# A change to a kernel

A Trainium2 kernel in Tile. Each change is traced through the code before it is run; then its result is given, and at the end why.

## The inputs

From the reference program:

~~~python
D_MODEL = 1024
BATCH = 1
SEQ = 512
DEPTH = 1
GRID_W = 64
CTX_LEN = 256
CONV_CH = 512
CONV_GROUPS = 8
GLA_HEADS = 4
GLA_DK = 64
GLA_DV = 128
GLA_KEY = GLA_HEADS * GLA_DK
GLA_VAL = GLA_HEADS * GLA_DV
GLA_GATE_RANK = 16
GLA_TAU = 16.0
GLA_CHUNK = 16
MIX_WIDTH = CONV_CH + GLA_VAL
OFF_AB = 0
OFF_AC = OFF_AB + CONV_CH
OFF_AX = OFF_AC + CONV_CH
OFF_Q = OFF_AX + CONV_CH
OFF_K = OFF_Q + GLA_KEY
OFF_V = OFF_K + GLA_KEY
OFF_R = OFF_V + GLA_VAL
OFF_GF = OFF_R + GLA_VAL
OFF_GB = OFF_GF + GLA_GATE_RANK
D_PROJ = OFF_GB + GLA_GATE_RANK
N_GROUPS = 4
EXPERTS_PER_GROUP = 4
N_EXPERTS = N_GROUPS * EXPERTS_PER_GROUP
TOP_K_IN_GROUP = 2
D_EXPERT = 512
LN_EPS = 1e-5
RMS_EPS = 1e-6
DEEPNORM_ALPHA = (2.0 * DEPTH) ** 0.25
DEEPNORM_BETA = (8.0 * DEPTH) ** -0.25
kernel_name = "hymba_conv_gla_hmoe_diffusion_layer"
_drawn_inputs = setup_inputs
def setup_inputs(seed: int = 0) -> dict:
    key = jax.random.key(seed)
    ks = jax.random.split(key, 28)
    f32 = jnp.float32
    L, D = DEPTH, D_MODEL
    def nrm(k, shape, s):
        return jax.random.normal(k, shape, f32) * s
    return {
        "x": nrm(ks[0], (BATCH, SEQ, D), 1.0),
        "c": nrm(ks[1], (BATCH, D), 1.0),
        "ctx": nrm(ks[2], (BATCH, CTX_LEN, D), 1.0),
        "c_ctx": nrm(ks[3], (D,), 1.0),
        "ln_in_g": 1.0 + nrm(ks[4], (D,), 0.02),
        "ln_in_b": nrm(ks[5], (D,), 0.02),
        "w_ada": nrm(ks[6], (L, D, 6 * D), D ** -0.5),
        "b_ada": nrm(ks[7], (L, 6 * D), 0.02),
        "w_in": nrm(ks[8], (L, D, D_PROJ), D ** -0.5),
        "conv_w": nrm(ks[9], (L, 3, CONV_CH), 3 ** -0.5),
        "conv_b": nrm(ks[10], (L, CONV_CH), 0.02),
        "gate_w2_fwd": nrm(ks[11], (L, GLA_GATE_RANK, GLA_KEY), GLA_GATE_RANK ** -0.5),
        "gate_b_fwd": nrm(ks[12], (L, GLA_KEY), 0.02),
        "gate_w2_bwd": nrm(ks[13], (L, GLA_GATE_RANK, GLA_KEY), GLA_GATE_RANK ** -0.5),
        "gate_b_bwd": nrm(ks[14], (L, GLA_KEY), 0.02),
        "gla_norm_g": 1.0 + nrm(ks[15], (L, GLA_DV), 0.02),
        "w_out": nrm(ks[16], (L, MIX_WIDTH, D), MIX_WIDTH ** -0.5 * DEEPNORM_BETA),
        "ln1_g": 1.0 + nrm(ks[17], (L, D), 0.02),
        "ln1_b": nrm(ks[18], (L, D), 0.02),
        "router_group_w": nrm(ks[19], (L, D, N_GROUPS), D ** -0.5),
        "router_group_b": nrm(ks[20], (L, N_GROUPS), 0.01),
        "router_expert_w": nrm(ks[21], (L, D, N_EXPERTS), D ** -0.5),
        "router_expert_b": nrm(ks[22], (L, N_EXPERTS), 0.01),
        "expert_w1": nrm(ks[23], (L, N_EXPERTS, D, D_EXPERT), D ** -0.5),
        "expert_w3": nrm(ks[24], (L, N_EXPERTS, D, D_EXPERT), D ** -0.5),
        "expert_w2": nrm(ks[25], (L, N_EXPERTS, D_EXPERT, D), D_EXPERT ** -0.5 * DEEPNORM_BETA),
        "ln2_g": 1.0 + nrm(ks[26], (L, D), 0.02),
        "ln2_b": nrm(ks[27], (L, D), 0.02),
    }
def setup_inputs(seed=0):
    import zlib
    import numpy as np
    out = dict(_drawn_inputs(seed))
    spreads = {}
    factors = {'ctx': 2.789,
     'conv_b': 7.85,
     'gate_b_fwd': 8.0,
     'gate_b_bwd': 8.0,
     'gla_norm_g': 7.885,
     'router_group_b': 23.423,
     'router_expert_b': 22.979,
     'ln2_g': 8.096,
     'ln2_b': 8.78}
    for name, (base, spread) in spreads.items():
        noise = np.random.default_rng([zlib.crc32(name.encode()), seed]).standard_normal(out[name].shape)
        drawn = base * np.exp(spread * noise) if base else spread * noise
        out[name] = jnp.asarray(drawn.astype(out[name].dtype))
    for name, factor in factors.items():
        out[name] = (out[name] * factor).astype(out[name].dtype)
    return out
~~~

## The kernel

This version passes the check below. Parts that the changes do not touch are left out, as marked.

~~~python
import math
from contextlib import ExitStack, contextmanager, nullcontext
import concourse.bass as bass
import concourse.tile as tile
from concourse import mybir
from concourse._compat import with_exitstack
FT = mybir.dt.float32
FR = mybir.dt.float32r
BF = mybir.dt.bfloat16
I32 = mybir.dt.int32
U8 = mybir.dt.uint8
AF = mybir.ActivationFunctionType
OP = mybir.AluOpType
AX = mybir.AxisListType
PSUM = bass.MemoryType.PSUM
P = 128
D = 1024
KC = D // P
T = 512
NT = T // P
CT = 256
NCT = CT // P
GW = 64
NH = 4
DK = 64
DV = 128
C = 64
NCH = T // C
OFF_AB, OFF_AC, OFF_AX, OFF_Q, OFF_K, OFF_V, OFF_R, OFF_GF = 0, 512, 1024, 1536, 1792, 2048, 2560, 3072
DPROJ = 3104
TAU = 16.0
LN_EPS = 1e-5
RMS_EPS = 1e-6
ALPHA = 2.0 ** 0.25
NE, NG, EG = 16, 4, 4
# ... lines 36 to 42 stand in the diff
PR_TOK = 500
STEPS = ["s0 F h0 s1 F y0 h1 s2 F y1 h2 s3 F y2 h3 F y3 F".split()]
WARM0, WARM1, WARM2, WARM4 = 28, 8, 10, 38
def dview(ap, off, pat):
    return bass.AP(tensor=ap.tensor, offset=ap.offset + off, ap=pat)
@with_exitstack
def layer(ctx: ExitStack, tc: tile.TileContext, a, out, dbg=None):
    nc = tc.nc
    V, S, G, PE = nc.vector, nc.scalar, nc.gpsimd, nc.tensor
    const = ctx.enter_context(tc.tile_pool(name="const", bufs=1))
    drp = ctx.enter_context(tc.tile_pool(name="drp", bufs=1, space=bass.MemoryType.DRAM))
    psx = ExitStack()
    ps = psx.enter_context(tc.tile_pool(name="ps", bufs=1, space=PSUM))
    wsp = ctx.enter_context(tc.tile_pool(name="wsp", bufs=1))
    rt = ctx.enter_context(tc.tile_pool(name="rt", bufs=1))
    ph1 = ExitStack()
    sb = ph1.enter_context(tc.tile_pool(name="sb", bufs=1))
    def pmm(w=512, name="mm"):
        return ps.tile([P, w], FT, name=name, tag="mm", bufs=2)
# ... lines 62 to 67 left out
    def p8(shape, dt, name):
        return sb.tile(shape, dt, name=name, tag="p8", bufs=5)
    def h8(shape, dt, name):
        return wsp.tile(shape, dt, name=name, tag="h8", bufs=4)
    def q4(shape, dt, name):
        return sb.tile(shape, dt, name=name, tag="q4", bufs=1)
    def m8(shape, dt, name):
        return wsp.tile(shape, dt, name=name, tag="mw", bufs=2)
    def e8(shape, dt, name):
        return wsp.tile(shape, dt, name=name, tag="ew", bufs=2)
    def gated(ins, dep):
        tc.add_manual_dep(ins.ins, dep.ins.name, mybir.DependencyInfo(mybir.DependencyClass.Sync,
                                                                      mybir.DependencyReason.DATA))
    @contextmanager
    def in_order(*engines, dma=False):
# ... lines 83 to 85 left out
        for e in engines:
            prev = None
            for i in bb.instructions[n0:]:
                if i.engine != e.engine or ("DMA" in type(i).__name__) != dma:
                    continue
                if prev is not None:
# ... lines 92 to 96 left out
    def t2(shape, dt, name):
        return sb.tile(shape, dt, name=name, tag="t2", bufs=4)
    def u2(shape, dt, name):
        return sb.tile(shape, dt, name=name, tag="u2", bufs=2)
    def raw8(shape, name="raw"):
        return wsp.tile(shape, FT, name=name, tag="raw", bufs=4)
    def halves(shape, dt, name, pool=p8):
        n = shape[1] // 2
        parts = [pool([shape[0], n] + shape[2:], dt, f"{name}{i}") for i in range(2)]
        return [parts[k // n][:, k % n] for k in range(2 * n)]
    def mm(o, lhsT, rhs, prio=0, **kw):
        if not prio:
            return PE.matmul(o, lhsT, rhs, **kw)
        with tc.high_priority(prio):
            return PE.matmul(o, lhsT, rhs, **kw)
    def transpose4(pool_tile, srcs, prio=0):
        for j, s in enumerate(srcs):
            if prio:
                with tc.high_priority(prio):
                    PE.transpose(pool_tile[:, j * P:(j + 1) * P], s, ident)
            else:
                PE.transpose(pool_tile[:, j * P:(j + 1) * P], s, ident)
    def warm(n, bank=None):
        o = (bank or pbg)()
        for _ in range(n):
            PE.transpose(o[:, :P], ident, ident)
    class Bank:
        def __init__(self, prio=0):
            self.first, self.prio = None, prio
        def mm(self, o, lhsT, rhs):
            kw = dict(start=self.first is None, stop=False, skip_group_check=True)
            if self.first is None:
                self.first = mm(o, lhsT, rhs, self.prio, **kw)
                return
            with tc.issue_after(self.first.ins):
                mm(o, lhsT, rhs, self.prio, **kw)
    start = ExitStack()
    start.enter_context(in_order(PE, V, S))
    xz = halves([P, NT, D], FT, "xz", m8)
    for i in range(NT):
        nc.sync.dma_start(xz[i], a["x"][0, i * P:(i + 1) * P, :])
    vecs = [t2([P, P], FT, "vecs") for _ in range(2)]
    for v in vecs:
        V.memset(v, 0.0)
    jp = t2([P, P], I32, "jp")
    G.iota(jp, pattern=[[1, P]], base=0, channel_multiplier=-1)
    ident = const.tile([P, P], FT)
    V.tensor_scalar(ident, jp, 0.0, None, op0=OP.is_equal)
# ... lines 145 to 162 left out
    vload(V1B, 8, a["ln1_b"][0])
    sel = sb.tile([P, 32], FT, name="sel")
    V.tensor_reduce(sel, ident.rearrange("p (j q) -> p q j", q=32), axis=AX.X, op=OP.add)
# ... lines 166 to 172 left out
    def ada_load(c0, hf, tile8=None):
# ... lines 174 to 180 left out
    def ada_mm(pa, r, half, prio, q=0, last=True):
# ... lines 182 to 192 left out
        for q, (c0, hf) in enumerate(parts):
# ... lines 194 to 218 left out
        V.tensor_scalar(dst, src, eps, None, op0=OP.add)
        pows.append(G.tensor_tensor(dst, dst, nhalf[:, :dst.shape[1]], op=OP.pow))
    def ln_finish(pool, st, name, keep=False):
        mv = pool.tile([P, 4], FT, name=name + "mv", tag="mvk" if keep else "mv", bufs=4)
        V.bn_aggr(mv[:, 0:2], st)
        rstd_of(mv[:, 2:3], mv[:, 1:2], LN_EPS)
        if not keep:
            ln_bias(mv)
        return mv
    def ln_bias(mv):
        V.scalar_tensor_tensor(mv[:, 3:4], mv[:, 0:1], -1.0, mv[:, 2:3], op0=OP.mult, op1=OP.mult)
    def ln_bn(pool, src, name):
        st = pool.tile([P, 2, 6], FT, name=name + "st", tag="bn", bufs=4)
# ... lines 232 to 239 left out
        S.activation(dst, src, AF.Identity, bias=mv[:, 3:4], scale=mv[:, 2:3])
# ... lines 241 to 265 left out
    def x_transpose(i):
        for h in range(2):
            pt = ptp()
# ... lines 269 to 287 left out
                hi = wsp.tile([P, step, w], FR, name="whi", tag="whi", bufs=4)
                lo = wsp.tile([P, step, w], FR, name="wlo", tag="wlo", bufs=4)
# ... lines 290 to 306 left out
        mm(o, lh, rh, start=first, stop=False)
        mm(o, lh, rl, start=False, stop=False)
        mm(o, ll, rh, start=False, stop=last)
# ... lines 310 to 319 left out
    def dup(dst, src, h0, scale):
        for j in range(2):
            for half in range(2):
                S.activation(dst[half * DK:(half + 1) * DK, h0 + j, :], src[j * DK:(j + 1) * DK, :], AF.Copy,
                             scale=scale)
# ... lines 325 to 334 left out
    pa = [pgl(), pgl()]
# ... lines 336 to 357 left out
    V.tensor_scalar(tri, jp, 0.0, None, op0=OP.is_gt)
    onepi = sb.tile([P, P], FT, name="onepi")
    V.tensor_scalar(onepi, ident, 1.0, None, op0=OP.add)
# ... lines 361 to 368 left out
        V.scalar_tensor_tensor(w_, jp, 0.0, blk, op0=op_, op1=OP.mult)
# ... lines 370 to 386 left out
        for part in range(3):
# ... lines 388 to 393 left out
    pa = [pgl(), pbg()]
# ... lines 395 to 431 left out
    for i in range(NCT):
        with tc.issue_after(ends[V]):
            mv = ln_stats(sb, cz[:, i, :], "c")
        affine(cz[:, i, :], cz[:, i, :], mv)
    zcT_ = m8([P, KC, CT], FT, "zcT")
    for k2 in range(0, KC, 2):
        pt = ptp()
# ... lines 439 to 485 left out
        S.activation(m, pz, AF.Identity, bias=vcol[:, VGB + h:VGB + h + 1])
# ... lines 487 to 491 left out
        V.scalar_tensor_tensor(m, m, 0.0, e, op0=OP.min, op1=OP.subtract)
# ... lines 493 to 516 left out
        exps.append(S.activation(ep, d, AF.Exp, scale=1.0 / TAU))
        exps.append(S.activation(d, d, AF.Exp, scale=-1.0 / TAU))
        V.tensor_tensor(qst[:, h, :], qst[:, h, :], ep, op=OP.mult)
        V.tensor_tensor(kst[:, h, :], kst[:, h, :], d, op=OP.mult)
    for h in range(NH):
        g = logsig_cum(lowC, h, CT, ones_c)
        last = sb.tile([P, 1], FT, name="clast", tag="clast", bufs=2)
        V.tensor_scalar(last[0:DK], g[0:DK, CT - 1:CT], 1.0 / TAU, None, op0=OP.mult)
        V.tensor_scalar(last[DK:P], g[DK:P, 0:1], 1.0 / TAU, None, op0=OP.mult)
        exps.append(S.activation(g, g, AF.Exp, bias=last, scale=-1.0 / TAU))
# ... lines 527 to 536 left out
    for i in range(NCT):
        pt = ptp()
        transpose4(pt, [kcs[:, h, i * P:(i + 1) * P] for h in range(NH)])
        S.copy(kcT[:, i].rearrange("p h d -> p (h d)"), pt)
    st = halves([P, NCH, NH, DV], FT, "st", lambda *z: (m8 if z[2] == "st1" else p8)(*z))
# ... lines 542 to 552 left out
    for i in range(NT):
        pt = ptp()
# ... lines 555 to 585 left out
    def conv(half):
        us, ys = [], []
        if half == 0:
            yl = [sb.tile([P, T], FR, name="yl0", tag=f"low{T}", bufs=1), t2([P, T], FR, "yl0")]
        else:
            y8 = q4([P, 2, T], FR, "yl1")
            yl = [y8[:, 0], y8[:, 1]]
# ... lines 593 to 629 left out
    for _ in conv(0):
# ... lines 631 to 639 left out
    def brow(t, ap1d):
        return nc.sync.dma_start(t, dview(ap1d, 0, [[0, P], [1, D]]))
# ... lines 642 to 663 left out
    def heads(i):
        A, qh = Aq[i]
        po = pgl(512, "po")
# ... lines 667 to 675 left out
        V.tensor_tensor(sq, ov, ov, op=OP.mult)
        ss = sb.tile([P, NH], FT, name="ss", tag="ss", bufs=4)
        V.tensor_reduce(ss, sq, axis=AX.X, op=OP.add)
# ... lines 679 to 684 left out
    def y_out(i):
        ov, tsl = ovs[i], slice(i * P, (i + 1) * P)
        pt = ptp()
# ... lines 688 to 702 left out
    for _ in rest:
# ... lines 704 to 713 left out
    S.activation(l1ga, l1ga, AF.Copy, scale=ALPHA)
# ... lines 715 to 721 left out
    for q, w_ in enumerate((wa, wr)):
        V.tensor_reduce(wsum[:, q], w_[:, :, :20].rearrange("p k c -> p c k"), axis=AX.X, op=OP.add)
    pw = pbg()[:, :40].rearrange("p (q c) -> p q c", q=2)
    mm(pw, onesf, wsum, start=True, stop=True)
# ... lines 726 to 729 left out
    tokd = drp.tile([T + P, D], FT, name="tokd")
    yd = drp.tile([T + P, D], FT, name="yd")
    zero = t2([P, 512], FT, "zero")
    V.memset(zero, 0.0)
    for h in range(2):
        S.dma_start(tokd[T:T + P, h * 512:(h + 1) * 512], zero)
        S.dma_start(yd[T:T + P, h * 512:(h + 1) * 512], zero)
    lg = sb.tile([P, NT, 20], FT, name="lg")
    st1 = sb.tile([P, NT, 3, 6], FT, name="st1")
    plg = [pgl(512, "plg") for _ in range(2)]
    def wout(i, W, q, c0, w):
        sl, wsl = slice(c0, c0 + w), slice(c0 % 512, c0 % 512 + w)
# ... lines 742 to 745 left out
        V.scalar_tensor_tensor(x1[i][:, sl], x1[i][:, sl], ALPHA, t, op0=OP.mult, op1=OP.add)
        V.bn_stats(st1[:, i, q, :], x1[i][:, sl])
    def logits(i, c0, w):
        pt = ptp()
        transpose4(pt, [x1[i][:, c0 + k * P:c0 + (k + 1) * P] for k in range(w // P)])
        xT = t2([P, 4, P], FT, "xT")
        S.copy(xT[:, :w // P].rearrange("p k t -> p (k t)"), pt[:, :w])
        def partial():
            for k in range(c0 // P, (c0 + w) // P):
                j = k % 4
                mm(plg[k // 4][32 * j:32 * (j + 1), i * P:(i + 1) * P], wa[:, k, :], xT[:, k - c0 // P, :],
                   start=True, stop=True)
        return partial
    def norm(i):
        mv = ln_finish(sb, st1[:, i, :3 if i == NT - 1 else 2], "x1")
        lt = sb.tile([P, 20], FT, name="lt", tag="lt", bufs=2)
        V.scalar_tensor_tensor(lt, wsum[:, 0], mv[:, 3:4], wsum[:, 1], op0=OP.mult, op1=OP.add)
        pl = pbg()[:, :32]
        for h in range(2):
            ls = sb.tile([P, P], FT, name="ls", tag="as", bufs=2)
            lsc = S.copy(ls, plg[h][:, i * P:(i + 1) * P])
            mm(pl, ls, sel, PR_TOK, start=h == 0, stop=h == 1)
        lastl = V.scalar_tensor_tensor(lg[:, i, :], pl[:, :20], mv[:, 2:3], lt,
                                       op0=OP.mult, op1=OP.add)
        with tc.issue_after(lsc.ins):
            affine_act(x1[i], x1[i], mv)
        S.dma_start(tokd[i * P:(i + 1) * P, :], x1[i])
        for h in range(2 if i < NT - 2 else 0):
            xg = wsp.tile([P, 512], FT, name="xg", tag="xg", bufs=2)
            cs = slice(h * 512, (h + 1) * 512)
            G.tensor_tensor(xg, x1[i][:, cs], l1ga[:, cs], op=OP.mult)
            nc.sync.dma_start(yd[i * P:(i + 1) * P, cs], xg)
# ... lines 778 to 781 left out
    for n_ in range(len(steps) + 1):
        if n_ < len(steps):
            i, c0, w, q = steps[n_]
            if i == 0:
                W = [None] * KC, [None] * KC
                for kh in (1, 0):
                    r = raw8([P, 4, 512])
                    nc.sync.dma_start(r, dview(a["w_out"], kh * 512 * D + c0, [[D, P], [P * D, 4], [1, 512]]))
# ... lines 790 to 794 left out
            wout(i, W, q, c0, w)
        if n_ > 0:
            i, c0, w, q = steps[n_ - 1]
            lgq.append((logits(i, c0, w), i, q))
        while len(lgq) > (1 if n_ < len(steps) else 0):
# ... lines 800 to 803 left out
    PIECES = [("expert_w1", 0), ("expert_w3", 0), ("expert_w1", 1), ("expert_w3", 1),
              ("expert_w2", 0), ("expert_w2", 1)]
    def piece_src(nm, ev, h):
        src = a[nm][0, ev:ev + 1] if isinstance(ev, int) else a[nm][0, bass.ds(ev, 1)]
        n = src.shape[1] // 2
# ... lines 809 to 811 left out
    wts = {NE + s: [] for s in range(NS)}
    ring = 0
    def ring_tile(shape):
        nonlocal ring
        tag = RING[ring % len(RING)]
        ring += 1
        return raw8(shape) if tag == "raw" else (e8 if tag == "ew" else h8 if tag == "h8" else m8)(shape, FT, "ew")
    def load_piece(e, ev, n):
        nm, h = PIECES[n]
        r = ring_tile([P, 2, 1024] if nm == "expert_w2" else [P, 4, 512])
        d = nc.sync.dma_start(r, piece_src(nm, ev, h))
        wts[e].append(r)
        return d
    def load_first(n):
        while ring < n:
            load_piece(NE + ring // 6, ring // 6, ring % 6)
    load_first(10)
    def rtile(shape, name, dt=FT):
        return rt.tile(shape, dt, name=name)
    NC1 = NE + NS
    w4 = rtile([P, 4], "w4")
    G.iota(w4, pattern=[[-1, 4]], base=4, channel_multiplier=0, allow_small_or_imprecise_dtypes=True)
    i16 = rtile([P, NE], "i16")
# ... lines 835 to 848 stand in the diff
            V.memset(part[R][q * (P // R):(q + 1) * (P // R)], float(q))
    repeat = {}
    for R in (2, 4):
        n = P // R
        t_ = rt.tile([P, R, n], FT, name=f"rep{R}")
        for q in range(R):
            pr = slice(q * n, (q + 1) * n)
            G.tensor_copy(t_[pr], ident[pr, None, pr].to_broadcast([n, R, n]))
        repeat[R] = t_.rearrange("s q i -> s (q i)")
    dum = rtile([P, 2], "dum")
    V.tensor_scalar(dum[:, 0:1], pcol, float(T), None, op0=OP.add)
    V.tensor_scalar(dum[:, 1:2], dum[:, 0:1], -1.0, None, op0=OP.mult)
# ... lines 861 to 863 left out
    NA = 6
    aux = rtile([P, NT, NC1, NA], "aux", BF)
    V.tensor_copy(aux[:, :, :, 0], pcol[:, :, None].to_broadcast([P, NT, NC1]))
    for i in range(NT):
        V.memset(aux[:, i, :, 1], float(i * P))
    V.memset(aux[:, :, :, 2], 1.0)
    def b3(x, n):
        return x[:, :, None].to_broadcast([P, NT, n])
    def argmax1(l, name):
        mx = rtile([P, NT], name + "m")
        V.tensor_reduce(mx, l, axis=AX.X, op=OP.max)
        e = rtile([P, NT, 4], name + "e")
        V.tensor_tensor(e, l, b3(mx, 4), op=OP.is_ge)
        V.tensor_tensor(e, e, w4[:, None, :].to_broadcast([P, NT, 4]), op=OP.mult)
        m2 = rtile([P, NT], name + "k")
        V.tensor_reduce(m2, e, axis=AX.X, op=OP.max)
        V.tensor_tensor(e, e, b3(m2, 4), op=OP.is_equal)
# ... lines 881 to 883 left out
    V.tensor_tensor(sx, lg[:, :, 0:4], b3(gm, 4), op=OP.subtract)
# ... lines 885 to 889 left out
    V.tensor_reduce(sl4, selg.rearrange("p n g j -> p n j g"), axis=AX.X, op=OP.add)
# ... lines 891 to 895 left out
    V.tensor_tensor(dw, m2, m1, op=OP.subtract)
# ... lines 897 to 899 left out
    for c_, o_ in enumerate((o1, o2)):
# ... lines 901 to 903 left out
        oc.append(t.rearrange("p n g j -> p n (g j)"))
    mm_ = rtile([P, NT, NE], "mmb", BF)
    V.tensor_tensor(mm_, oc[0], oc[1], op=OP.add)
# ... lines 907 to 909 left out
    for i in range(NT):
        grp.mm(pp[:, i * NE:(i + 1) * NE], tri, mm_[:, i, :])
        for i2 in range(i):
            grp.mm(pp[:, i * NE:(i + 1) * NE], onb, mm_[:, i2, :])
    for i in range(NT):
        grp.mm(pp[:, NT * NE:(NT + 1) * NE], onb, mm_[:, i, :])
    warm(WARM1)
    pg = rtile([P, NT], "pg")
    V.tensor_reduce(pg, sx, axis=AX.X, op=OP.add)
    V.reciprocal(pg, pg)
    dn = rtile([P, NT], "dn")
    V.tensor_scalar(dn, dw, 1.0, None, op0=OP.add)
    V.reciprocal(dn, dn)
    wc = [rtile([P, NT], "wc0"), rtile([P, NT], "wc1")]
    V.tensor_tensor(wc[0], dn, pg, op=OP.mult)
    V.tensor_tensor(wc[1], wc[0], dw, op=OP.mult)
# ... lines 926 to 928 left out
    V.tensor_tensor(cnt, pp[:, NT * NE:(NT + 1) * NE], e0c, op=OP.subtract)
    V.tensor_scalar(cnt, cnt, 0.0, None, op0=OP.max)
    posr = rtile([P, NT, NC1], "posr")
    wgt = rtile([P, NT, NC1], "wgt")
    tw = rtile([P, NT, NS], "tw")
    V.tensor_tensor(posr[:, :, NE:], pos[:, :, :NS], mm_[:, :, :NS], op=OP.mult)
# ... lines 935 to 938 left out
    def weight_parts(cs, n):
        w, t = wgt[:, :, cs], tt_[:, :, :n]
        V.tensor_copy(aux[:, :, cs, 3], w)
        V.tensor_tensor(t, w, aux[:, :, cs, 3], op=OP.subtract)
        V.tensor_copy(aux[:, :, cs, 4], t)
        V.tensor_tensor(aux[:, :, cs, 5], t, aux[:, :, cs, 4], op=OP.subtract)
    weight_parts(slice(NE, NC1), NS)
    ph1.close()
    psx.close()
    ps2 = ctx.enter_context(tc.tile_pool(name="ps2", bufs=1, space=PSUM))
    mo = ctx.enter_context(tc.tile_pool(name="mo", bufs=1))
    def pt_(name="pt"):
        return ps2.tile([P, 512], FT, name=name, tag="t", bufs=2)
    def pb_(name="pb"):
# ... lines 953 to 963 stand in the diff
    def scatter(o, idx, R):
        G.indirect_dma_start(out=yd.rearrange("t (r w) -> (t r) w", r=R),
                             out_offset=bass.IndirectOffsetOnAxis(ap=idx[:, :1], axis=0),
                             in_=o, in_offset=None, compute_op=OP.add)
    def low_of(lo, src, hi):
        lows.append(V.tensor_tensor(lo, src, hi.bitcast(FT), op=OP.subtract))
    def hl_tiles(n, name):
        return [mo.tile([P, n, P], FR, name=name + x, tag=name + x, bufs=2) for x in "hl"]
    g2x = {}
    class Group:
        def __init__(self, oh, auxj, blocks):
            self.oh, self.auxj = oh, auxj
            self.n = sum(P // R for R, _ in blocks)
            self.blocks = [(Block if R == 1 else SmallBlock)(self, R, o) for R, o in blocks]
        def slots(self):
            n = self.n
            pa = pt_("psl")
            for i in range(NT):
                mm(pa[:n, :NA], self.oh[:, i, :n], self.auxj(i), start=i == 0, stop=i == NT - 1)
            sa = mo.tile([P, 8], FT, name="sa", tag="sa", bufs=8)[:n]
            V.tensor_copy(sa[:, :NA], pa[:n, :NA])
            V.scalar_tensor_tensor(sa[:, 0:1], sa[:, 2:3], dum[:n, 1:2], sa[:, 0:1], op0=OP.mult, op1=OP.add)
            idx = mo.tile([P, 1], I32, name="idx", tag="idx", bufs=8)[:n]
            V.tensor_scalar(idx, sa[:, 0:1], sa[:, 1:2], dum[:n, 0:1], op0=OP.add, op1=OP.add)
            self.g = gxs[ngx[0] % len(gxs)][:n]
            ngx[0] += 1
            kw = dict(bounds_check=T - 1, oob_is_err=False) if ngx[0] > NS else {}
            self.last = G.indirect_dma_start(out=self.g, out_offset=None, in_=tokd,
                                             in_offset=bass.IndirectOffsetOnAxis(ap=idx[:, :1], axis=0), **kw)
            V.tensor_scalar(sa[:, 6:7], sa[:, 3:4], sa[:, 4:5], sa[:, 5:6], op0=OP.add, op1=OP.add)
            self.w = sa[:, 6:7]
            self.idx = idx
            if self.n < P or self.blocks[0].R > 1:
                V.tensor_scalar(sa[:, 7:8], sa[:, 0:1], sa[:, 1:2], dum[:n, 0:1], op0=OP.add, op1=OP.add)
                self.sa = sa
# ... lines 999 to 1001 left out
        def load(self):
# ... lines 1003 to 1006 left out
            else:
                self.xt = mo.tile([P, KC, FIRST], FT, name="xt", tag="xt", bufs=2)
            for hf in range(2):
                pt = pt_()
                gh = self.g[:, hf * 512:(hf + 1) * 512]
                for c in range(4):
                    PE.transpose(pt[:, c * n:(c + 1) * n], gh[:, c * P:(c + 1) * P], ident[:n, :n])
                v = pt[:, :4 * n].rearrange("p (c n) -> p c n", c=4)
                ks = slice(4 * hf, 4 * hf + 4)
                if big:
                    hi, lo = self.X
                    for c in range(4):
# ... lines 1019 to 1021 left out
                        else:
                            S.activation(v[:, c], v[:, c], AF.Identity, bias=B, scale=A)
                    S.copy(hi[:, ks], v)
# ... lines 1025 to 1031 left out
    class Block:
# ... lines 1033 to 1036 left out
        def start(self):
            self.H = [pb_(), pb_()]
# ... lines 1039 to 1043 left out
        def gate(self):
            self.A = hi, lo = hl_tiles(4, "A")
            s_ = mo.tile([P, 512], FT, name="s", tag="s", bufs=2)
            for q in range(2):
                cs = slice(q * 256, (q + 1) * 256)
                S.activation(s_[:, cs], self.H[0][:, cs], AF.Silu)
                V.scalar_tensor_tensor(s_[:, cs], self.H[1][:, cs], self.group.w, s_[:, cs], op0=OP.mult, op1=OP.mult)
                pt = pt_()
                transpose4(pt, [s_[:, q * 256 + o * P:q * 256 + (o + 1) * P] for o in range(2)])
                v = pt[:, :2 * P].rearrange("p (k t) -> p k t", k=2)
                fs = slice(2 * q, 2 * q + 2)
                S.copy(hi[:, fs], v)
                low_of(lo[:, fs], v, hi[:, fs])
        def outputs(self, q, W):
            ah, al = self.A
            if q == 0:
                self.os = [pb_() for n in range(2)]
            for f in (2 * q, 2 * q + 1):
                h_, l_ = W[0][f % 2], W[1][f % 2]
# ... lines 1063 to 1069 stand in the diff
                ns = slice(n * 512, (n + 1) * 512)
                V.tensor_tensor(ob[:, ns], os_[n], g2b[:, ns], op=OP.mult)
            scatter(ob, self.group.idx, 1)
    class SmallBlock:
        def __init__(self, group, R, o):
            self.group, self.R, self.n, self.o = group, R, P // R, o
        def table(self):
            R, n = self.R, self.n
            pr = slice(self.o, self.o + n)
            pa = pt_("ptb")
            mm(pa[:, :2], repeat[R][pr], self.group.sa[pr, 6:8], start=True, stop=True)
            self.w = mo.tile([P, 1], FT, name="wt", tag="wt", bufs=6)
            V.tensor_copy(self.w, pa[:, 0:1])
            self.idx = mo.tile([P, 1], I32, name="idx", tag="idx4", bufs=6)
            V.tensor_scalar(self.idx, pa[:, 1:2], float(R), part[R], op0=OP.mult, op1=OP.add)
        def start(self):
            self.ph = pb_()
        def products(self, c, wts):
# ... lines 1088 to 1090 left out
            for k in range(4):
                for q in range(R):
                    wi, part_ = divmod(q, gw)
                    mm(self.ph[q * n:(q + 1) * n, :w], self.group.xt[:, 4 * c + k, self.o:self.o + n],
                       wts[2 * c + wi][:, k, part_ * w:(part_ + 1) * w],
                       start=c == 0 and k == 0, stop=c == 1 and k == 3)
        def gate(self):
# ... lines 1098 to 1100 left out
            self.at = mo.tile([P, 4, n], FT, name="at", tag="at", bufs=2)
            hs = mo.tile([P, 512], FT, name="hs", tag="s", bufs=2)
            S.copy(hs[:, :m * P], self.ph[:, :m * P])
            sg = mo.tile([P, 4, n], FT, name="sg", tag="sg", bufs=1)
            pt = pt_()
            transpose4(pt, [hs[:, c * P:(c + 1) * P] for c in range(m)])
            v = pt[:, :m * P].rearrange("p (c i g s) -> p i g c s", i=2, g=gw, s=n)
            for g_ in range(gw):
                fs = slice(m * g_, m * g_ + m)
                S.activation(sg[:, fs], v[:, 0, g_], AF.Silu)
                V.tensor_tensor(self.at[:, fs], v[:, 1, g_], sg[:, fs], op=OP.mult)
        def outputs(self, h, w2):
            R, n = self.R, self.n
            ow = D // R
            if h == 0:
                self.po = pb_()
            for f in (2 * h, 2 * h + 1):
# ... lines 1118 to 1133 stand in the diff
        groups, off = [], 0
        while off < cap:
            R = next(R for R in (1, 2, 4) if P // R <= cap - off or R == 4)
            if off % P == 0:
                groups.append([])
            groups[-1].append((R, off % P))
            off += P // R
        return groups
    class Job:
        def __init__(self, cap, ohs, auxj):
            self.groups = [Group(oh, auxj, bs) for oh, bs in zip(ohs, parts_of(cap))]
            blocks = [b for g in self.groups for b in g.blocks]
            self.big = [b for b in blocks if b.R == 1]
            self.small = [b for b in blocks if b.R > 1]
            self.steps = 4 * bool(self.big) + 2 * bool(self.small)
        def slots(self):
            for g in self.groups:
                g.slots()
            self.last = self.groups[-1].last
# ... lines 1153 to 1158 left out
        def hidden(self, wts):
            for b in self.big + self.small:
                b.start()
            for c in range(2):
                for wi in range(2):
                    if self.big:
                        W = split(wts[2 * c + wi], 512)
                        for b in self.big:
                            b.products(c, wi, *W)
                        yield
                if self.small:
                    for b in self.small:
                        b.products(c, wts)
                    yield
# ... lines 1173 to 1179 stand in the diff
                    W = split(wts[4 + q], 1024)
                for f in between[q]() if between else ():
                    pass
                for b in self.big:
                    b.outputs(q, W)
# ... lines 1185 to 1191 stand in the diff
        return [one_hot(lambda i: posr[:, i, j:j + 1], float(b * P), sum(P // R for R, _ in g))
                for b, g in enumerate(parts_of(cap_of(j)))]
    jobs = {}
    def prep(j):
        jobs[j] = Job(cap_of(j), ohs[j], lambda i: aux[:, i, j, :])
        jobs[j].slots()
    seq = [NE + s for s in range(NS)] + ORDER
    ohs = {}
    chain = ExitStack()
    chain.enter_context(in_order(V))
    for g, n in zip(gxs, [FIRST] * NS + [0, 0]):
        gv = g[n:].rearrange("p (k t) -> p k t", t=P)
        S.activation(gv, ident[n:, None, :].to_broadcast([P - n, KC, P]), AF.Copy, scale=0.0)
    for j in seq[:NS]:
        ohs[j] = hots(j)
        warm(WARM2, pt_)
        prep(j)
    warm(WARM4, pt_)
# ... lines 1210 to 1217 left out
    V.tensor_reduce(rk, cmp, axis=AX.X, op=OP.add)
    V.tensor_tensor(pos, pos, e0c[:, None, :].to_broadcast([P, NT, NE]), op=OP.subtract)
    eq_ = mtile([P, NT, NE], "eq")
    def by_rank(c_):
        jr = mtile([P, NT], "jr")
        V.tensor_tensor(tt_, oc[c_], rk[:, None, :].to_broadcast([P, NT, NE]), op=OP.mult)
        V.tensor_reduce(jr, tt_, axis=AX.X, op=OP.add)
        pc = mtile([P, NT], "pc")
        V.tensor_tensor(tt_, oc[c_], pos, op=OP.mult)
        V.tensor_reduce(pc, tt_, axis=AX.X, op=OP.add)
        V.tensor_tensor(eq_, i16[:, None, :].to_broadcast([P, NT, NE]), b3(jr, NE), op=OP.is_equal)
        if c_ == 0:
            V.tensor_tensor(posr[:, :, :NE], eq_, b3(pc, NE), op=OP.mult)
            V.tensor_tensor(wgt[:, :, :NE], eq_, b3(wc[c_], NE), op=OP.mult)
        else:
            V.tensor_tensor(tt_, eq_, b3(pc, NE), op=OP.mult)
            V.tensor_tensor(posr[:, :, :NE], posr[:, :, :NE], tt_, op=OP.add)
# ... lines 1235 to 1237 left out
    for _ in jobs[seq[0]].load():
        pass
    for j in seq[:NS]:
        jobs[j].tables()
    by_rank(1)
    weight_parts(slice(0, NE), NE)
    ohs[seq[NS]] = hots(seq[NS])
    eqr = mtile([P, NE, NE], "eqr")
    V.tensor_tensor(eqr, b_bc, rk[:, None, :].to_broadcast([P, NE, NE]), op=OP.is_equal)
    V.tensor_tensor(cmp, eqr, j_bc, op=OP.mult)
    order = mtile([P, NE], "order", I32)
    with nc.allow_low_precision("small integers"):
        V.tensor_reduce(order, cmp, axis=AX.X, op=OP.add)
    l1g = mo.tile([P, D], FT, name="l1g", tag="ob", bufs=2)
    brow(l1g, a["ln1_g"])
    S.activation(l1g, l1g, AF.Copy, scale=ALPHA)
    for i in range(NT - 2, NT):
        V.tensor_tensor(x1[i], x1[i], l1g, op=OP.mult)
        nc.sync.dma_start(yd[i * P:(i + 1) * P, :], x1[i])
    ohs[seq[NS + 1]] = hots(seq[NS + 1])
    chain.close()
    mark = mo.tile([P, 1], FT, name="mark")
# ... lines 1260 to 1281 stand in the diff
    for _ in jobs[seq[1]].load():
        pass
    prep(seq[NS])
    def some(steps, n):
        def f():
            for _ in range(n):
                if next(steps, steps) is steps:
                    return
                yield
        return f
    for n_, j in enumerate(seq):
        jn, jnn = (seq[n_ + q] if n_ + q < len(seq) else None for q in (1, 2))
        if n_ + 1 >= NS and jn is not None:
            ev = nc.sync.value_load(order[0:1, jn:jn + 1], min_val=0, max_val=NE - 1)
            wts[jn] = []
            for q in range(6):
                load_piece(jn, ev, q)
        rest = range(jobs[j].steps - 1)
        for q in rest:
            if q == rest[-1] and n_ >= NS:
                jobs[j].tables()
            next(run[j])
        if n_ == 0:
            prep(seq[NS + 1])
            g2b = mo.tile([P, D], FT, name="g2b")
            bcast_cols(g2b, 1, pb_)
            for R in (2, 4):
                w = D // R
                t = mo.tile([P, w], FT, name=f"g2x{R}")
                for q in range(R):
                    pr = slice(q * (P // R), (q + 1) * (P // R))
                    S.copy(t[pr, :], g2b[pr, q * w:(q + 1) * w])
                g2x[R] = t
        if jn is not None:
            run[jn] = jobs[jn].hidden(wts[jn])
            next(run[jn])
        with tc.high_priority(PR_SPLIT):
            jobs[j].gate()
        if n_ == 8:
# ... lines 1321 to 1367 stand in the diff
    for j in range(NE):
        V.memset(capr[:, j:j + 1], float(CAPS[j]))
    exc = mtile([P, NE], "exc")
    V.tensor_tensor(cmp, eqr, cnt[:, None, :].to_broadcast([P, NE, NE]), op=OP.mult)
    V.tensor_reduce(exc, cmp, axis=AX.X, op=OP.add)
    V.tensor_tensor(exc, exc, capr, op=OP.subtract)
    nbk = mtile([P, NE], "nbk")
    V.tensor_scalar(nbk, exc, 0.0, None, op0=OP.is_gt)
    for m in range(1, T // P):
        V.scalar_tensor_tensor(nbk, exc, float(m * P), nbk, op0=OP.is_gt, op1=OP.add)
    one16 = mtile([P, NE], "one16")
    V.memset(one16, 1.0)
    endb = mtile([P, NE], "endb")
    V.tensor_tensor_scan(endb, one16, nbk, 0.0, op0=OP.mult, op1=OP.add)
    nfbi = mtile([P, 1], "nfbi", I32)
# ... lines 1383 to 1385 left out
    V.tensor_reduce(fbt[:, :, 0], cmp, axis=AX.X, op=OP.add)
    eqf = mo.tile([P, NE, NE], FT, name="eqf", tag="oh", bufs=4)
    V.tensor_tensor(eqf, j_bc, fbt[:, :, 0][:, :, None].to_broadcast([P, NE, NE]), op=OP.is_equal)
    V.tensor_tensor(endb, endb, nbk, op=OP.subtract)
    V.scalar_tensor_tensor(endb, endb, -float(P), capr, op0=OP.mult, op1=OP.add)
    V.tensor_tensor(cmp, eqf, endb[:, None, :].to_broadcast([P, NE, NE]), op=OP.mult)
    V.tensor_reduce(fbt[:, :, 1], cmp, axis=AX.X, op=OP.add)
# ... lines 1393 to 1396 left out
    fbe = mtile([P, NE], "fbe", I32)
    with nc.allow_low_precision("small integers"):
        V.tensor_reduce(fbe, cmp, axis=AX.X, op=OP.add)
    late.close()
    nfb = nc.values_load(nfbi[0:1, 0:1], min_val=0, max_val=NE)
    with tc.For_i(0, nfb) as it:
        fbc = mo.tile([P, 2], FT, name="fbc")
        V.tensor_copy(fbc, fbt[:, bass.ds(it, 1), :].rearrange("p b c -> p (b c)"))
        eqj = mo.tile([P, NE], FT, name="eqj")
        V.tensor_scalar(eqj, i16, fbc[:, 0:1], None, op0=OP.is_equal)
        eqb = eqj[:, None, :].to_broadcast([P, NT, NE])
        sx_ = mo.tile([P, NT, NE], FT, name="fsx")
        pj = mo.tile([P, NT], FT, name="fpj")
        V.tensor_tensor(sx_, posr[:, :, :NE], eqb, op=OP.mult)
        V.tensor_reduce(pj, sx_, axis=AX.X, op=OP.add)
        ax = mo.tile([P, NT, NA], BF, name="fax")
        V.tensor_copy(ax[:, :, 0:3], aux[:, :, 0, 0:3])
        wp = mo.tile([P, NT], FT, name="fwp")
        for m in range(3, NA):
            V.tensor_tensor(sx_, aux[:, :, :NE, m], eqb, op=OP.mult)
            V.tensor_reduce(wp, sx_, axis=AX.X, op=OP.add)
            V.tensor_copy(ax[:, :, m], wp)
        fev = nc.sync.value_load(fbe[0:1, bass.ds(it, 1)], min_val=0, max_val=NE - 1)
        job = Job(P, [one_hot(lambda i: pj[:, i:i + 1], fbc[:, 1:2], P)], lambda i: ax[:, i, :])
        job.slots()
        wts[-1] = []
        for q in range(6):
            load_piece(-1, fev, q)
        for _ in job.load():
            pass
        for _ in job.hidden(wts[-1]):
# ... lines 1428 to 1434 stand in the diff
        "expert_w2", "ln2_g", "ln2_b"]
def kernel(**inputs):
    import numpy as _np
    import concourse.bacc as _bacc
    import concourse.tile as _tile
    from concourse import mybir as _mybir
    from concourse.bass_utils import run_bass_kernel_spmd as _run
    nc = _bacc.Bacc("TRN2", target_bir_lowering=False, num_devices=1, dynamic_dma_scratch_size=8192)
    arrays, aps = {}, {}
    for name in _INS:
        x = _np.ascontiguousarray(inputs[name])
        arrays[f"in_{name}_dram"] = x
        aps[name] = nc.dram_tensor(f"in_{name}_dram", x.shape, _mybir.dt.from_np(x.dtype), kind="ExternalInput").ap()
    out = nc.dram_tensor("out_0_dram", (1, T, D), FT, kind="ExternalOutput").ap()
# ... lines 1449 to 1452 left out
~~~

## The check

Each version is built for the chip and then run in the instruction-level simulator with its race detector on. The run must end, and the outputs must be finite and agree with the reference within bounds. A version can fail by a data race, a semaphore race, a deadlock, NaN or inf, wrong values, a read of memory that it has not written, or a refusal by the build. The simulator fills memory that was never written with NaN and refuses most reads of bytes that still belong to an earlier tile. Tile gives a tile its slot at its first write; tiles of one tag take their slots in the order in which the code first writes them, while other ready work may be reordered; a deadlock over slots is found when the kernel is built. The race detector takes semaphore waits and drains, with what follows from them, as order. Queue order serves between TensorE's matmuls and transposes, except in the row-tile case below; on another engine it does not order a compute instruction's write after an earlier compute instruction's read, whatever the distance. It also counts as data races, when nothing orders them, two engines on one PSUM bank and 32-partition quadrant, reads included; two matmuls from different row tiles of one tiling mode into one bank and quadrant; and two Pool instructions in which different Q7 cores both read or both write the same 16 partitions, the cores being counted from each operand's start partition. A wait on an engine's compute instruction covers its earlier compute instructions. Most reads of SBUF or PSUM bytes last written under another tensor's name are refused, padding included.

## Change 1, to the kernel above

~~~diff
--- before.py
+++ after.py
@@ -36,7 +36,7 @@
 BIG = 3.0e38
 NS = 2
 FIRST = 96
-CAPS = [192, 160] + [128] * 3 + [96] * 2 + [64] * 3 + [32] * 3 + [31] + [0] * 2
+CAPS = [192, 160] + [128] * 3 + [96] * 2 + [64] * 3 + [32] * 4 + [0] * 2
 ORDER = [10, 5, 4, 6, 11, 3, 1, 2, 8, 7, 0, 9, 12, 13]
 PR_SPLIT = 2000
 PR_ADA = 1000
@@ -835,14 +835,9 @@
     G.iota(i16, pattern=[[1, NE]], base=0, channel_multiplier=0, allow_small_or_imprecise_dtypes=True)
     pcol = rtile([P, 1], "pcol")
     G.iota(pcol, pattern=[[0, 1]], base=0, channel_multiplier=1, allow_small_or_imprecise_dtypes=True)
-    jl = ORDER[-1]
-    RL = next(R for R in (1, 2, 4) if P // R <= CAPS[jl] or R == 4)
-    slotc, part = {}, {}
-    for R in (1, RL):
-        n = P // R
-        t_ = rt.tile([P, R, n], BF, name=f"slot{R}")
-        G.iota(t_, pattern=[[0, R], [1, n]], base=1, channel_multiplier=0, allow_small_or_imprecise_dtypes=True)
-        slotc[R] = t_.rearrange("p r n -> p (r n)")
+    t_ = rt.tile([P, P], BF, name="slot1")
+    G.iota(t_, pattern=[[1, P]], base=1, channel_multiplier=0, allow_small_or_imprecise_dtypes=True)
+    slotc, part = t_, {}
     for R in (2, 4):
         part[R] = rt.tile([P, 1], FT, name=f"part{R}")
         for q in range(R):
@@ -953,11 +948,13 @@
         return ps2.tile([P, 512], FT, name=name, tag="b", bufs=6)
     def mtile(shape, name, dt=FT):
         return mo.tile(shape, dt, name=name)
-    def one_hot(posj, off, n, R=1, oh=None):
+    def oh_tile():
+        return mo.tile([P, NT, P], BF, name="oh", tag="oh", bufs=4)
+    def one_hot(posj, off, n, oh=None):
         if oh is None:
-            oh = mo.tile([P, NT, P], BF, name="oh", tag="oh", bufs=4)
+            oh = oh_tile()
         for i in range(NT):
-            V.tensor_scalar(oh[:, i, :n], slotc[R][:, :n], off, posj(i), op0=OP.add, op1=OP.is_equal)
+            V.tensor_scalar(oh[:, i, :n], slotc[:, :n], off, posj(i), op0=OP.add, op1=OP.is_equal)
         return oh
     gxs = [mo.tile([P, D], FT, name=f"gx{n}") for n in range(4)]
     ngx = [0]
@@ -1063,7 +1060,7 @@
                 for n in range(2):
                     ns = slice(n * 512, (n + 1) * 512)
                     mm3(self.os[n], ah[:, f, :], al[:, f, :], h_[:, ns], l_[:, ns], f == 0, f == 3)
-        def store(self, wide=None):
+        def store(self):
             os_ = self.os
             ob = mo.tile([P, D], FT, name="ob", tag="ob", bufs=2)
             for n in range(2):
@@ -1118,16 +1115,10 @@
                 for q in range(R):
                     mm(self.po[q * n:(q + 1) * n, :ow], self.at[:, f, :], w2[:, f % 2, q * ow:(q + 1) * ow],
                        start=f == 0, stop=f == 3)
-        def store(self, wide=None):
+        def store(self):
             R, n, po = self.R, self.n, self.po
             ow = D // R
-            if wide is not None:
-                for q in range(R):
-                    pr = slice(q * n, (q + 1) * n - 1)
-                    V.scalar_tensor_tensor(wide[pr, q * ow:(q + 1) * ow], po[pr, :ow], self.w[pr], g2x[R][pr],
-                                           op0=OP.mult, op1=OP.mult)
-                return
-            ob = mo.tile([P, ow], FT, name="ob", tag="ob", bufs=2)
+            self.ob = ob = mo.tile([P, ow], FT, name="ob", tag="ob", bufs=2)
             V.scalar_tensor_tensor(ob, po[:, :ow], self.w, g2x[R], op0=OP.mult, op1=OP.mult)
             scatter(ob, self.idx, R)
     def parts_of(cap):
@@ -1173,7 +1164,7 @@
         def gate(self):
             for b in self.big + self.small:
                 b.gate()
-        def outputs(self, wts, wide=None, between=()):
+        def outputs(self, wts, between=()):
             between = list(between)
             for q in range(2):
                 if self.big:
@@ -1185,7 +1176,7 @@
                 for b in self.small:
                     b.outputs(q, wts[4 + q])
             for b in self.big + self.small:
-                b.store(wide)
+                b.store()
     def cap_of(j):
         return FIRST if j >= NE else CAPS[j]
     def hots(j):
@@ -1260,22 +1251,96 @@
     ready = G.memset(mark, 0.0)
     tc.keep_in_program_order(ready)
     load_first(6 * NS)
-    def last_hot():
-        R = RL
-        n, w = P // R, D // R
-        assert CAPS[jl] == n - 1 and R > 1
-        ohl = mo.tile([P, NT, P], FT, name="ohl", tag="ob", bufs=2)
-        one_hot(lambda i: posr[:, i, jl:jl + 1], 0.0, P, R, ohl)
-        V.memset(ohl[:, :, n - 1::n], ALPHA)
-        ohT = mo.tile([P, T], FT, name="ohT", tag="Ah", bufs=2)
-        pt = pt_()
-        transpose4(pt, [ohl[:, i, :] for i in range(NT)])
-        S.copy(ohT, pt)
-        obw = mo.tile([P, D], FT, name="obw", tag="Xl", bufs=2)
-        G.memset(obw, 0.0)
-        for q in range(R):
-            G.dma_start(obw[(q + 1) * n - 1:(q + 1) * n, q * w:(q + 1) * w], dview(a["ln1_b"], q * w, [[0, 1], [1, w]]))
-        return ohT, obw
+    def brows(*tags):
+        rows = []
+        for nm, tag in zip(("ln2_g", "ln2_b", "ln1_b"), tags):
+            t = mo.tile([P, D], FT, name="lrow", tag=tag, bufs=2)
+            G.dma_start(t, dview(a[nm], 0, [[0, P], [1, D]]))
+            rows.append(t)
+        S.activation(rows[2], rows[2], AF.Copy, scale=ALPHA)
+        return rows
+    halfs = [slice(n * 512, (n + 1) * 512) for n in range(2)]
+    def reload():
+        ys = [wsp.tile([P, D], FT, name="y", tag="whi", bufs=4) for i in range(NT)]
+        for i in range(NT):
+            G.dma_start(ys[i], yd[i * P:(i + 1) * P, :])
+        return ys
+    outs = []
+    def norm_out(i, y, rows):
+        l2g, l2b, l1b = rows
+        V.tensor_tensor(y, y, l1b, op=OP.add)
+        st = mo.tile([P, 2, 6], FT, name="yst", tag="yst", bufs=4)
+        for n, ns in enumerate(halfs):
+            V.bn_stats(st[:, n, :], y[:, ns])
+        mv = ln_finish(mo, st, "yf", True)
+        V.scalar_tensor_tensor(y, y, mv[:, 0:1], l2g, op0=OP.subtract, op1=OP.mult)
+        S.activation(y, y, AF.Copy, scale=mv[:, 2:3])
+        V.tensor_tensor(y, y, l2b, op=OP.add)
+        outs.append(nc.sync.dma_start(out[0, i * P:(i + 1) * P, :], y))
+    LAST = 3
+    tail = {}
+    def tail_slots():
+        oh = oh_tile()
+        off = 0
+        for j in seq[-LAST:]:
+            n = sum(P // R for R, _ in parts_of(cap_of(j))[0])
+            for i in range(NT):
+                V.tensor_scalar(oh[:, i, off:off + n], slotc[:, :n], 0.0, posr[:, i, j:j + 1], op0=OP.add,
+                                op1=OP.is_equal)
+            tail[j] = off
+            off += n
+        assert off == P
+        pa = pt_("psl")
+        for i in range(NT):
+            mm(pa[:, :3], oh[:, i, :], aux[:, i, 0, :3], start=i == 0, stop=i == NT - 1)
+        sa = mo.tile([P, 8], FT, name="sa", tag="sa", bufs=8)
+        V.tensor_copy(sa[:, :3], pa[:, :3])
+        V.scalar_tensor_tensor(sa[:, 0:1], sa[:, 2:3], dum[:, 1:2], sa[:, 0:1], op0=OP.mult, op1=OP.add)
+        idx = mo.tile([P, 1], I32, name="idx", tag="idx", bufs=8)
+        V.tensor_scalar(idx, sa[:, 0:1], sa[:, 1:2], dum[:, 0:1], op0=OP.add, op1=OP.add)
+        same = mo.tile([P, LAST, P], FT, name="same", tag="Xl", bufs=2)
+        for m, j in enumerate(seq[-LAST:]):
+            b, = jobs[j].small
+            pa = pt_("psm")
+            for q in range(b.R):
+                for i in range(NT):
+                    mm(pa[q * b.n:(q + 1) * b.n, :P], oh[:, i, tail[j]:tail[j] + b.n], oh[:, i, :],
+                       start=i == 0, stop=i == NT - 1)
+            S.copy(same[:, m, :], pa[:, :P])
+            b.same = same[:, m, :]
+        return idx
+    def tail_rows(idx, l1b):
+        y = wsp.tile([P, D], FT, name="yl", tag="wlo", bufs=4)
+        G.indirect_dma_start(out=y, out_offset=None, in_=yd,
+                             in_offset=bass.IndirectOffsetOnAxis(ap=idx[:, :1], axis=0))
+        V.tensor_tensor(y, y, l1b, op=OP.add)
+        return y
+    def tail_first(y):
+        py = [pb_("py") for _ in range(2)]
+        for o, ns in zip(py, halfs):
+            mm(o, ident, y[:, ns], start=True, stop=False, skip_group_check=True)
+        return py
+    def tail_add(py, j, last=False):
+        b, = jobs[j].small
+        w = D // b.R
+        for q in range(b.R):
+            c0 = q * w
+            pr = slice(q * b.n, (q + 1) * b.n)
+            mm(py[c0 // 512][:, c0 % 512:c0 % 512 + w], b.same[pr], b.ob[pr, :w], start=False,
+               stop=last and (c0 + w) % 512 == 0, skip_group_check=True)
+    def tail_out(py, idx, y, rows):
+        l2g, l2b, _ = rows
+        st = mo.tile([P, 2, 6], FT, name="yst", tag="yst", bufs=4)
+        for n in range(2):
+            V.bn_stats(st[:, n, :], py[n])
+        mv = ln_finish(mo, st, "yf", True)
+        for n, ns in enumerate(halfs):
+            V.scalar_tensor_tensor(y[:, ns], py[n], mv[:, 0:1], l2g[:, ns], op0=OP.subtract, op1=OP.mult)
+            V.scalar_tensor_tensor(y[:, ns], y[:, ns], mv[:, 2:3], l2b[:, ns], op0=OP.mult, op1=OP.add)
+        d = G.indirect_dma_start(out=out[0], out_offset=bass.IndirectOffsetOnAxis(ap=idx[:, :1], axis=0),
+                                 in_=y, in_offset=None, bounds_check=T - 1, oob_is_err=False)
+        for o in outs:
+            gated(d, o)
     chain.enter_context(in_order(PE))
     run = {seq[0]: jobs[seq[0]].hidden(wts[seq[0]])}
     next(run[seq[0]])
@@ -1321,47 +1386,36 @@
             mid = lows[-1]
         if n_ + 4 < len(seq):
             ohs[seq[n_ + 4]] = hots(seq[n_ + 4])
-        if n_ == len(seq) - 4:
-            ohT, obw = last_hot()
+        if n_ == len(seq) - 1 - LAST:
+            tidx = tail_slots()
+            rows = brows("Xh", "Xh", "Xl")
+        if n_ == len(seq) - 2:
+            norm_out(1, ys[1], rows)
+            norm_out(2, ys[2], rows)
+            py = tail_first(ty)
+            tail_add(py, seq[-3])
+        if jn is None:
+            tail_add(py, seq[-2])
         if jn is not None:
             between = ()
             if jnn is not None:
                 steps = jobs[jnn].load()
                 between = [some(steps, len(jobs[jnn].groups)), some(steps, 2 * len(jobs[jnn].groups) + 1)]
-            jobs[j].outputs(wts[j], None, between)
+            jobs[j].outputs(wts[j], between)
         if n_ + 4 < len(seq):
             prep(seq[n_ + 4])
+        if n_ == len(seq) - 1 - LAST:
+            ys = reload()
+            ty = tail_rows(tidx, rows[2])
+        if n_ == len(seq) - 3:
+            norm_out(0, ys[0], rows)
+        if n_ == len(seq) - 2:
+            norm_out(3, ys[3], rows)
     chain.close()
-    l2 = ring_tile([P, 2, D])
-    l2g, l2b = l2[:, 0], l2[:, 1]
-    brow(l2g, a["ln2_g"])
-    brow(l2b, a["ln2_b"])
-    def finish():
-        ys = gxs
-        for i in range(NT):
-            nc.sync.dma_start(ys[i], yd[i * P:(i + 1) * P, :])
-        halfs = [slice(n * 512, (n + 1) * 512) for n in range(2)]
-        for i, y in enumerate(ys):
-            st = mo.tile([P, 2, 6], FT, name="yst", tag="yst", bufs=4)
-            py = [pb_("py") for _ in range(2)]
-            for o, ns in zip(py, halfs):
-                mm(o, ident, y[:, ns], start=True, stop=False)
-            for n, ns in enumerate(halfs):
-                mm(py[n], ohT[:, i * P:(i + 1) * P], obw[:, ns], start=False, stop=True)
-                V.bn_stats(st[:, n, :], py[n])
-            mv = ln_finish(mo, st, "yf", True)
-            for o, ns in zip(py, halfs):
-                V.scalar_tensor_tensor(y[:, ns], o, mv[:, 0:1], l2g[:, ns], op0=OP.subtract, op1=OP.mult)
-            for n, ns in enumerate(halfs):
-                if n and i < NT - 1:
-                    S.activation(y[:, ns], y[:, ns], AF.Copy, scale=mv[:, 2:3])
-                    G.tensor_tensor(y[:, ns], y[:, ns], l2b[:, ns], op=OP.add)
-                else:
-                    V.scalar_tensor_tensor(y[:, ns], y[:, ns], mv[:, 2:3], l2b[:, ns], op0=OP.mult, op1=OP.add)
-                nc.sync.dma_start(out[0, i * P:(i + 1) * P, ns], y[:, ns])
     with in_order(V, G):
-        jobs[seq[-1]].outputs(wts[seq[-1]], obw)
-        finish()
+        jobs[seq[-1]].outputs(wts[seq[-1]])
+        tail_add(py, seq[-1], True)
+        tail_out(py, tidx, ty, rows)
     late = ExitStack()
     late.enter_context(tc.issue_after(mid.ins))
     capr = mtile([P, NE], "capr")
@@ -1428,7 +1482,9 @@
             pass
         job.gate()
         job.outputs(wts[-1])
-        finish()
+        rows = brows("Xh", "Xh", "Xl")
+        for i, y in enumerate(reload()):
+            norm_out(i, y, rows)
 _INS = ["x", "c", "ctx", "c_ctx", "ln_in_g", "ln_in_b", "w_ada", "b_ada", "w_in", "conv_w", "conv_b",
         "gate_w2_fwd", "gate_b_fwd", "gate_w2_bwd", "gate_b_bwd", "gla_norm_g", "w_out", "ln1_g", "ln1_b",
         "router_group_w", "router_group_b", "router_expert_w", "router_expert_b", "expert_w1", "expert_w3",
~~~

### Trace

1. Hunks in order.
- `CAPS[13]` goes from 31 to 32.
- `slotc` becomes one BF tile `slot1`; `jl` and `RL` go.
- `oh_tile()` is added (tag "oh", bufs 4); `one_hot` loses `R`.
- `Block.store` and `SmallBlock.store` lose `wide`; `self.ob` keeps the tile of tag "ob" (bufs 2).
- `Job.outputs` loses `wide`.
- `last_hot` is replaced by `brows` (tags Xh, Xh, Xl), `reload` (tag whi), `norm_out`, `tail_slots` (oh, pt_, `same` on Xl), `tail_rows` (tag wlo), `tail_first`, `tail_add`, `tail_out` (PSUM tag "b", DRAM `out`).
- The main loop calls these; `finish` goes.
- The `For_i` body calls `brows`, `reload`, `norm_out`.

2. Indices. `seq` = [16, 17] + ORDER has 16 entries. `seq[-3:]` = [9, 12, 13], with caps 64, 32, 32. `parts_of(64)` gives R=2, n=64, and `parts_of(32)` gives R=4, n=32. The offsets are 0, 64, 96, and the total 128 meets `assert off == P`. Each job has one small block, so `b, = jobs[j].small` unpacks. The jobs exist in time: `prep(seq[15])` runs at n_=11 and `tail_slots` at n_=12.

3. Schedule.
- n_=12 (j=0, cap 192): `tail_slots`, `brows`, outputs, `reload`, `tail_rows`.
- n_=13 (j=9): outputs, `norm_out(0)`.
- n_=14 (j=12): `norm_out(1)`, `norm_out(2)`, `tail_first`, `tail_add(py, 9)`, outputs, `norm_out(3)`.
- n_=15 (j=13): `tail_add(py, 12)`.
- After the loop: outputs of 13, `tail_add(py, 13, True)`, `tail_out`.

Every `b.ob` is stored before its `tail_add`.

4. Slots of Xh and Xl. Two rows take Xh; `same` and the third row take Xl, all live to the end. The printed `hl_tiles` gives such tags bufs=2, and `self.X` is used under `if big`. The last big job is j=0, whose load runs in `between` at n_=10. Jobs 9, 12, 13 use `xt`. The allocation of `self.X` is left out. From the printed lines, no later tile asks for these tags before the `For_i` body.

5. Slots of whi and wlo. `ys` takes four whi slots and `ty` one wlo slot after the outputs of n_=12. In `hidden` and `outputs`, `split` is called only under `if self.big`, and jobs 9, 12, 13 have no big block, so nothing competes. Sizes: [P, D] fp32 is 4096 bytes; `step` in `split` is left out, so no sum is formed.

6. Slots of "ob". ob(9), ob(12), ob(13) use two slots. ob(13) needs the slot of ob(9), whose last reader `tail_add(py, 9)` stands earlier in the code. No cycle arises.

7. PSUM tag "b", six banks. At n_=14 the live tiles are ph(13), two `py` and po(12), with ph(12) freed by its gate. That is five at most, within six.

8. DRAM `yd`. `reload` reads after scatter(0) and before scatter(9). The gather and the scatters name the whole `yd` tile, so Tile's access history orders them. Tokens of the last three jobs are then rewritten into `out` by `tail_out`. Is that write ordered after the plain stores? `for o in outs: gated(d, o)` adds a Sync edge to all four stores, which closes it. Empty slots give idx = T + p, read zeroed rows of `yd`, and are dropped on output by `bounds_check=T - 1, oob_is_err=False`. A token held in two tail slots gets the same sum in both, since `same` marks both columns, so the repeated index carries equal data.

9. Matmuls in `tail_slots`. `mm(pa[q*b.n:(q+1)*b.n, :P], oh[:, i, ...], oh[:, i, :])` contracts over all 128 partitions, and each q writes its own quadrants with `start=i == 0`. These are column tiles with independent zero regions, the case the Trainium skill, "PSUM — Partial Sum Buffer", calls safe. Both operands are BF and the counts are exact.

10. Accumulation bits in `py`. `tail_first` writes the whole bank with `start=True` on 128 partitions, setting every bit. All later matmuls use `start=False` and add. The values are right if the writes are ordered.

11. Row tiles in `tail_add`. The line is `mm(py[c0 // 512][:, c0 % 512:c0 % 512 + w], b.same[pr], b.ob[pr, :w], ...)`, with `pr = slice(q * b.n, (q + 1) * b.n)`. The operands start at partition q·n, so each q is a different row tile, and the output spans all 128 partitions.
- j=9: R=2, w=512. q=0 uses rows 0–63 into py[0]; q=1 uses rows 64–127 into py[1]. The banks differ.
- j=12: R=4, w=256. q=0 uses rows 0–31 into py[0][:, 0:256]; q=1 uses rows 32–63 into py[0][:, 256:512]; q=2 uses rows 64–95 into py[1][:, 0:256]; q=3 uses rows 96–127 into py[1][:, 256:512].
- j=13: the same pattern.

So for j=12, q=0 and q=1 are two row tiles of the 32-row mode writing one bank on all four quadrants; q=2 and q=3 do likewise.

12. Does anything order q=0 before q=1? They are consecutive TensorE instructions. Their columns are disjoint, and both read tiles that were already complete for q=0: `same` from n_=12 and ob(12) from one VectorE instruction. The wait on ob(12) falls before q=0 and puts nothing between q=0 and q=1. `in_order(PE)` chains issue order; the class of its edge is in left-out lines. Tile gives two TensorE instructions on one bank queue order only, and the check states that queue order does not serve across row tiles. The Trainium skill, "PSUM — Partial Sum Buffer", says different row tiles cannot use one bank at the same time and software has to synchronise them. No `gated` call, drain or separate PSUM tile stands between these matmuls. The pair is a counted data race.

13. The removed `finish` used `mm(py[n], ohT[:, ...], obw[:, ns])` with all 128 rows, so it had no row-tile pair. In `SmallBlock.table`, each `repeat[R][pr]` matmul gets its own `pt_` tile. The conflict is therefore new with this change.

14. Remaining places. The operands at partition 96 match a legal tile position of 0/32/64/96. `G.dma_start` with a broadcast source and no cast is legal. `norm_out` works in place with equal start partitions. In `tail_out`, each VectorE instruction has one PSUM tensor input. In the `For_i` body, `reload` reads the first T rows of `yd` and `norm_out` rewrites `out`; the tiles of `reload` follow the `split` tiles in code order. The body's need for Xh and Xl is met once `tail_out` and the last `tail_add` release them.

15. Weighing. A build refusal for space or slots is possible through left-out sizes but is not shown by the printed lines. The row-tile pair in `tail_add(py, seq[-2])` at n_=15 occurs on every schedule, and again for job 13. The forecast is a data race on the bank of py[0], between the q=0 and q=1 matmuls.

Verdict before the run: it fails with a data race (chance of passing: 10 in 100).

### Result

The version failed with a data race.

~~~text
PsumBankConflict: PSUM bank conflict (core 0): PE WRITE(py_6009) and the earlier PE WRITE(py_6009) both use PSUM bank 2, partitions 0-31, and nothing orders them: the earlier instruction is PE instruction #3173 and engine PE is only synchronized with PE instructions through #3170. PSUM collision: two Tensor Engine matmuls from different row tiles (stationary operands at SBUF partitions 0 and 32, tiling mode 32x128) write the same PSUM bank quadrant (partitions 0-127 and 0-127) without ordering. The PE array runs different row tiles of one tiling mode concurrently; on trn2 this is NRT error 1004 (PSUM_COLLISION) at 4 or more fp32 columns per matmul and silently wrong sums at 1-2 columns.
Prior Instruction I-6082 :  PE Matmult wait:S[DVE_49]>=993 out=[dt.float32@py_6009_set:[[512, 128], [1, 256]]] in=[dt.float32@ob_6032_set:[[256, 32], [1, 256]], dt.float32@same_5666_set+128:[[384, 32], [1, 128]]] start_tensor_calc=False stop_tensor_calc=False tile_size=(32, 128) tile_position=(0, 0) 
Current Instruction I-6083 :  PE Matmult out=[dt.float32@py_6009_set+256:[[512, 128], [1, 256]]] in=[dt.float32@ob_6032_set+8192:[[256, 32], [1, 256]], dt.float32@same_5666_set+12416:[[384, 32], [1, 128]]] start_tensor_calc=False stop_tensor_calc=False tile_size=(32, 128) tile_position=(32, 0) 
~~~

## Trying a fix

Steps 11 and 12 found this: I-6082 and I-6083 are `tail_add`'s q=0 and q=1 for job 12, at stationary partitions 0 and 32, both writing `py_6009` in bank 2. Contracting all 128 partitions, over blocks spread into zeroed columns, removes every row-tile pair, job 13's too.

~~~diff
--- before.py
+++ after.py
@@ -1324,9 +1324,11 @@
         b, = jobs[j].small
         w = D // b.R
+        wide = mo.tile([P, D], FT, name="wide", tag="ob", bufs=2)
+        V.memset(wide, 0.0)
         for q in range(b.R):
-            c0 = q * w
             pr = slice(q * b.n, (q + 1) * b.n)
-            mm(py[c0 // 512][:, c0 % 512:c0 % 512 + w], b.same[pr], b.ob[pr, :w], start=False,
-               stop=last and (c0 + w) % 512 == 0, skip_group_check=True)
+            V.tensor_copy(wide[pr, q * w:(q + 1) * w], b.ob[pr, :w])
+        for o, ns in zip(py, halfs):
+            mm(o, b.same, wide[:, ns], start=False, stop=last, skip_group_check=True)
     def tail_out(py, idx, y, rows):
         l2g, l2b, _ = rows
~~~

Each bank now gets one matmul per job, with all 128 rows, so no two row tiles meet in `py`. Zeros outside each block keep the sums. `wide` adds no space: the tag "ob" already holds [P, D]. Its two slots alternate ob, wide, ob, wide, and every release stands earlier in the code. The main risk is a fault in `tail_out`, the repeated scatter indices or the `For_i` body that the first stop hid. Chance of passing: 77 in 100.

The patched version passed the check.

The run confirms that full-row contraction in `tail_add` removes the conflict, with the tail still built from `yd` and `b.ob`; the patched version was not run on a chip. The patch cures the fault: no row tiles write `py` any more. It adds a `V.memset` and R copies per job before the matmuls. The printed lines show no other place to mend.

## Why change 1 failed

The rule that decides the case is that two matmuls from different row tiles of one tiling mode must not write one PSUM bank and quadrant without ordering, even at disjoint columns. It comes from the check, and the Trainium skill, "PSUM — Partial Sum Buffer", agrees. Before the change, `finish` used `ohT` and `obw` on all 128 partitions, so it had no such pair.

A run on a chip would go wrong too: by that page, such writes of 4 or more fp32 columns raise error 1004, and these write 256 (not run on a chip).

The trace in hindsight. The forecast of a data race was right, and steps 11 and 12 decided it. Steps 4 and 5 rested on left-out lines (the allocation of `self.X`, `step` in `split`), and step 12 on the unprinted edge class of `in_order`. The result settles these: the build accepted the slots and the space, and the chain put no wait on the second matmul. The q = 2, q = 3 pair and job 13 had the same pattern but are not in the message; the patched version has neither. Two details were wrong without touching the verdict. Step 4 keeps all four tiles live to the end, but `rows[2]` (`l1b`) has its last reader in `norm_out(3, ys[3], rows)` at n_=14. Step 14 gives each VectorE instruction of `tail_out` one PSUM tensor input, but the second `V.scalar_tensor_tensor` reads only SBUF; at most one is what the rule asks.

To carry over. When a change slices both matmul operands by partition inside a loop, list each trip's start partition, output bank and output quadrants. Two trips with different row tiles of one tiling mode that write the same bank and quadrant need a semaphore wait or a drain between them, or separate banks or quadrants, or one row tile for both (full-row operands, as here), even when their columns are disjoint.
